# A change to a kernel

A Trainium2 kernel in Tile. Each change is traced through the code before it is run; then its result is given, and at the end why.

## The inputs

From the reference program:

~~~python
D_MODEL = 1024
BATCH = 1
SEQ = 1024
DEPTH = 1
GRID_W = 64
CTX_LEN = 256
MLA_HEADS = 8
QK_NOPE = 128
QK_ROPE = 64
V_DIM = 128
Q_LORA = 384
KV_LORA = 256
ROPE_BASE = 10000.0
ROPE_PAIRS = QK_ROPE // 4
Q_BLOCK = 128
ATTN_SCALE = (QK_NOPE + QK_ROPE) ** -0.5
MLA_WIDTH = MLA_HEADS * V_DIM
ML_HEADS = 4
ML_INNER = 1024
ML_HEAD_DIM = ML_INNER // ML_HEADS
QKV_BLOCK = 4
QKV_NBLK = ML_INNER // QKV_BLOCK
CONV_W = 5
CHUNK = 128
N_EXPERTS = 16
EXPERT_FF = 1024
CAP_FACTOR = 2
EPS = 1e-6
IN_SIZES = (Q_LORA, KV_LORA, QK_ROPE, ML_INNER, ML_INNER, D_MODEL, D_MODEL)
IN_DIM = Q_LORA + KV_LORA + QK_ROPE + 2 * ML_INNER + 2 * D_MODEL
kernel_name = "hybrid_mla_mlstm_ec_moe_dit"
~~~

The reference program's inputs, by name, type and shape:

~~~text
x: float32 [1, 1024, 1024]
c: float32 [1, 1024]
ctx: float32 [1, 256, 1024]
c_ctx: float32 [1024]
w_mod: float32 [1, 1024, 6144]
b_mod: float32 [1, 6144]
norm1: float32 [1, 1024]
w_in: float32 [1, 1024, 4800]
q_norm: float32 [1, 384]
w_uq: float32 [1, 384, 1536]
kv_norm: float32 [1, 256]
w_ukv: float32 [1, 256, 2048]
conv_w: float32 [1, 5, 1024]
conv_b: float32 [1, 1024]
w_qblk: float32 [1, 256, 4, 4]
w_kblk: float32 [1, 256, 4, 4]
w_vblk: float32 [1, 256, 4, 4]
w_gate: float32 [1, 3072, 16]
b_gate: float32 [1, 16]
ml_norm: float32 [1, 1024]
ml_skip: float32 [1, 1024]
w_out: float32 [1, 1024, 1024]
norm2: float32 [1, 1024]
w_router: float32 [1, 1024, 16]
w_e_gate: float32 [1, 16, 1024, 1024]
w_e_up: float32 [1, 16, 1024, 1024]
w_e_down: float32 [1, 16, 1024, 1024]
final_norm: float32 [1024]
~~~

## The kernel

This version passes the check below. Parts that the changes do not touch are left out, as marked.

~~~python
from contextlib import ExitStack
import numpy as np
import concourse.bass as bass
import concourse.tile as tile
from concourse import mybir
import concourse._compat as _compat
def _quiet(msg, *args, **kwargs):
    kwargs.pop("level", None)
_compat.warn_once_per_call_stack = _quiet
_compat.log.warn_once_per_call_stack = _quiet
try:
    bass.log.warn_once_per_call_stack = _quiet
# ... lines 13 to 21 left out
PSUM = bass.MemoryType.PSUM
DRAM = bass.MemoryType.DRAM
P = 128
D = 1024
T = 1024
TC = 256
TA = T + TC
# ... lines 29 to 31 left out
NE = 16
SCALE = (128 + 64) ** -0.5
SEGS = [(0, 512), (512, 512), (1024, 256)]
# ... lines 35 to 44 left out
U_, WK_, KEEP_, FL_, WI_ = 3, 8, 9, 10, 11
N_EARLY, N_LATE, N_HI = 5, 6, 4
N_RAW = N_EARLY + N_LATE
def rows_bcast(ap, n, offset=0):
    return bass.AP(tensor=ap.tensor, offset=ap.offset + offset, ap=[[0, P], [1, n]])
def body(tc, A, out, dbg=None, upto=99):
    nc = tc.nc
    dbg = dbg or {}
    V, S, G, TE = nc.vector, nc.scalar, nc.gpsimd, nc.tensor
    def dump(name, src, dst=None):
        if name in dbg:
            nc.sync.dma_start(dbg[name] if dst is None else dst(dbg[name]), src)
    def mm(o, l, r, start, stop):
        TE.matmul(o, l, r, start=start, stop=stop, skip_group_check=True)
    def split(hi, lo, raw):
        S.copy(hi, raw)
        V.tensor_sub(lo, raw, hi)
    es = ExitStack()
    cp = es.enter_context(tc.tile_pool(name="consts", bufs=1))
    dr = es.enter_context(tc.tile_pool(name="dram", bufs=1, space=DRAM))
# ... lines 65 to 67 left out
    kpe_d = dr.tile([2, P, TA], F32, name="kpe_d")
# ... lines 69 to 81 left out
    ones = cp.tile([P, P], F32, name="ones")
    V.memset(ones, 1.0)
    sq_q = cp.tile([P, 8], F32, name="sq_q")
# ... lines 85 to 88 left out
    def rstd_from(pool, dst, ss, n, tags=None):
# ... lines 90 to 93 left out
        V.tensor_scalar(v, ss, 1.0 / n, EPS, op0=ALU.mult, op1=ALU.add)
# ... lines 95 to 97 left out
        V.scalar_tensor_tensor(v, v, -0.5, t, op0=ALU.mult, op1=ALU.mult)
        V.scalar_tensor_tensor(dst, v, 1.5, t, op0=ALU.add, op1=ALU.mult)
    def rstd_dve(pool, dst, ss, n):
        w = dst.shape[1]
        v = pool.tile([P, w], F32, name=f"rv{w}", bufs=2)
        t = pool.tile([P, w], F32, name=f"rt{w}", bufs=2)
        y = pool.tile([P, w], F32, name=f"ry{w}", bufs=2)
        V.tensor_scalar(v, ss, 1.0 / n, EPS, op0=ALU.mult, op1=ALU.add)
        V.tensor_scalar(y.bitcast(I32), v.bitcast(I32), -0.5, float(0x5f3759df), op0=ALU.mult, op1=ALU.add)
        for k in range(3):
            V.tensor_mul(t, v, y)
            V.scalar_tensor_tensor(t, t, -0.5, y, op0=ALU.mult, op1=ALU.mult)
            V.scalar_tensor_tensor(dst if k == 2 else y, t, 1.5, y, op0=ALU.add, op1=ALU.mult)
# ... lines 111 to 120 left out
    hT = [[hpool.tile([P, 8, n], F32R, name=f"hT{s}_{i}") for i, (o, n) in enumerate(SEGS)] for s in range(2)]
    pw_ = tc.tile_pool(name="pw", bufs=1, reuse_waits="tile")
    pw = pw_.__enter__()
    psm_ = tc.tile_pool(name="psm", bufs=1, space=PSUM, reuse_waits="tile")
    psm = psm_.__enter__()
    whi, wlo = {}, {}
    def load_w(b):
        w = pw.tile([P, 8, P], F32, name="wraw", bufs=2)
        nc.sync.dma_start(w, A["win"][b])
        hi = pw.tile([P, 8, P], F32R, name="whi", bufs=2)
        lo = pw.tile([P, 8, P], F32R, name="wlo", bufs=2)
        split(hi, lo, w)
        whi[b], wlo[b] = hi, lo
    def proj(b, si):
        o, n = SEGS[si]
        ps = psm.tile([P, 512], F32, name="mm", bufs=4)
        for k in range(8):
            mm(ps[:, :n], whi[b][:, k, :], hT[0][si][:, k, :], k == 0, False)
            mm(ps[:, :n], whi[b][:, k, :], hT[1][si][:, k, :], False, False)
            mm(ps[:, :n], wlo[b][:, k, :], hT[0][si][:, k, :], False, k == 7)
        return ps[:, :n]
    with tc.tile_pool(name="p0", bufs=1) as p0, tc.tile_pool(name="ps0", bufs=1, space=PSUM) as ps0:
# ... lines 143 to 150 left out
        def turn_x(si, d, dst):
            for c, dg in enumerate(diag[si]):
                mm(dst[:, c * P:(c + 1) * P], xs[SEGS[si][0] // P + c][:, d * P:(d + 1) * P], dg, True, True)
        diag = {}
        def norms(si):
            o, n = SEGS[si]
            tiles = range(o // P, (o + n) // P)
            ss = p0.tile([P, len(tiles)], F32, name=f"ss{len(tiles)}", bufs=2)
            for c, i in enumerate(tiles):
                jk = p0.tile([P, D], BF16, name="jkx", bufs=1)
                S.activation(jk, xs[i], AF.Square, accum_out=ss[:, c:c + 1])
            rstd_dve(p0, ss, ss, D)
            diag[si] = []
            for c, i in enumerate(tiles):
                dg = p0.tile([P, P], F32, name="dg", bufs=5)
                V.tensor_scalar(dg, ident, ss[:, c:c + 1], None, op0=ALU.mult)
                diag[si].append(dg)
        for i in range(4):
            load_x(i)
        for c in range(2):
            for q in range(2):
# ... lines 172 to 174 left out
                S.copy(sbc[c][:, q * 512:(q + 1) * 512], tp)
        norms(0)
        for d in range(8):
            tp = ps0.tile([P, 512], F32, name="tp", bufs=2)
            turn_x(0, d, tp)
            S.copy(xT[:, d, :], tp)
        mps = [ps0.tile([2, 512], F32, name="mps", bufs=2) for n in range(2)]
        for k in range(8):
            wt = p0.tile([P, D], F32, name="wm", bufs=4)
            nc.sync.dma_start(wt, A["wmod_s"][k * P:(k + 1) * P])
            for c in range(2):
                jk = p0.tile([P, D], BF16, name="jk", bufs=1)
                V.scalar_tensor_tensor(jk, wt, 1.0, sbc[c], op0=ALU.mult, op1=ALU.mult, accum_out=b1[:, k, c:c + 1])
# ... lines 188 to 191 left out
        with tc.issue_after(last.ins):
            load_w(0)
            load_x(4)
            load_x(5)
        for n in range(2):
            S.copy(mrow[:, n * 512:(n + 1) * 512], mps[n])
# ... lines 198 to 200 left out
        V.tensor_tensor(a1, mt, col("bmod", 8, 8)[:, :, None].to_broadcast([P, 8, 2]), op=ALU.add)
        V.scalar_tensor_tensor(a1, a1, 1.0, col("norm1", 0, 8)[:, :, None].to_broadcast([P, 8, 2]),
                               op0=ALU.add, op1=ALU.mult)
        V.tensor_tensor(b1, b1, col("bmod", 0, 8)[:, :, None].to_broadcast([P, 8, 2]), op=ALU.add)
        def hidden(si, d, src):
            n, kind = SEGS[si][1], 0 if si < 2 else 1
# ... lines 207 to 218 left out
        load_w(1)
        load_x(8)
        load_x(9)
        for si in (1, 2):
            norms(si)
            for d in range(8):
                tp = ps0.tile([P, 512], F32, name="tp", bufs=2)
                turn_x(si, d, tp)
                hidden(si, d, tp[:, :SEGS[si][1]])
    if "hT" in dbg:
        for si, (o, n) in enumerate(SEGS):
            for s in range(2):
                nc.sync.dma_start(dbg["hT"][s][:, :, o:o + n], hT[s][si].bitcast(F32))
    xca = xcpool.tile([P, 8, T], F32, name="xca")
    xc = [xca[:, b, :] for b in range(8)]
    with ExitStack() as s1:
        ps1 = s1.enter_context(tc.tile_pool(name="ps1", bufs=1, space=PSUM, reuse_waits="tile"))
        pa_ = tc.tile_pool(name="pa", bufs=1, reuse_waits="tile")
        p1 = pa_.__enter__()
# ... lines 238 to 246 left out
        for b in range(8):
            bt = p1.tile([P, 3, P], F32, name="bt", bufs=2)
            nc.sync.dma_start(bt, A["bdT"][b])
            wps = ps1.tile([P, 512], F32, name="tr", bufs=4)
# ... lines 251 to 256 left out
        for b in range(8):
            if b > 0:
                load_w(b)
# ... lines 260 to 263 left out
            for si, (o, n) in enumerate(SEGS):
                ps = proj(b, si)
                S.copy(xm[:, off[si]:off[si] + n], ps)
            cv = p1.tile([P, TA + 4], F32, name="cv", bufs=2)
            cw = lambda w: col("convw", b * 5 + w)
            V.tensor_scalar(cv, xm[:, 0:TA + 4], cw(0), col("convb", b), op0=ALU.mult, op1=ALU.add)
            for w in range(1, 5):
                V.scalar_tensor_tensor(cv, xm[:, w:w + TA + 4], cw(w), cv, op0=ALU.mult, op1=ALU.add)
# ... lines 272 to 274 left out
            for x in range(2):
                vk = p1.tile([P, 10, P], F32, name=f"vk{x}", bufs=2)
                for q in range(0, 10, 3):
                    m = min(3, 10 - q)
                    tr = ps1.tile([P, 3, 144], F32, name="tr", bufs=4)
# ... lines 280 to 291 left out
        gate_prep(tc, A, pg, ps1, gacc, gat, rows_d, ident, ones)
# ... lines 293 to 295 left out
        p1 = pa_.__enter__()
        sb = p1.tile([P, D], F32, name="sb")
        for k in range(0, 8, 4):
            tr = ps1.tile([P, 512], F32, name="tr", bufs=4)
            for c in range(4):
                TE.transpose(tr[:, c * P:(c + 1) * P], sil[:, k + c, 0:1].to_broadcast([P, P]), ident)
            S.copy(sb[:, k * P:(k + 4) * P], tr)
        for j in range(8):
            sz = p1.tile([P, T], F32, name="sz", bufs=2)
            for w in (2, 0, 1):
                b = 14 + 8 * w + j
                load_w(b)
                if w < 2:
                    sg = p1.tile([P, T], F32, name="sg", bufs=2)
                for si in range(2):
                    o, n = SEGS[si]
                    ps = proj(b, si)
                    if w == 2:
                        S.activation(sz[:, o:o + n], ps, AF.Sigmoid)
                    else:
                        S.activation(sg[:, o:o + n], ps, AF.Sigmoid)
                        if w == 0:
                            V.tensor_mul(sg[:, o:o + n], sg[:, o:o + n], sz[:, o:o + n])
                if w == 0:
                    nc.sync.dma_start(g2_d[j], sg)
                if w == 1:
                    nc.sync.dma_start(g1_d[j], sg)
            for jj in range(4 * j, 4 * j + 4):
                wt = p1.tile([P, D], F32, name="wt", bufs=2)
                nc.sync.dma_start(wt, A["wmod_b"][jj * P:(jj + 1) * P])
                jk = p1.tile([P, D], F32, name="jk", bufs=1)
                V.scalar_tensor_tensor(jk, wt, 1.0, sb, op0=ALU.mult, op1=ALU.mult, accum_out=bcols[:, jj:jj + 1])
        V.tensor_add(bcols, bcols, col("bmod", 16, 32))
        V.tensor_scalar(bcols[:, 16:24], bcols[:, 16:24], 1.0, None, op0=ALU.add)
        V.tensor_mul(bcols[:, 16:24], bcols[:, 16:24], col("norm2", 0, 8))
        pa_.__exit__(None, None, None)
        pa_ = tc.tile_pool(name="pb", bufs=1, reuse_waits="tile")
        p1 = pa_.__enter__()
        qlp = tc.tile_pool(name="qlat", bufs=1, side="right", reuse_waits="tile")
        qlpool = qlp.__enter__()
        qh = qlpool.tile([P, 3, T], F32R, name="qh")
        ql = qlpool.tile([P, 3, T], F32R, name="ql")
        wqp = tc.tile_pool(name="wq", bufs=1, side="right", reuse_waits="tile")
        wq = wqp.__enter__()
        wqr = [wq.tile([P, 2, 3, P], F32, name="wqr")]
        wpr = wq.tile([P, 3, 512], F32, name="wpr")
        perm = p1.tile([P, P], F32, name="perm")
        nc.sync.dma_start(perm, A["perm"])
        ropek = []
        for si in range(2):
            ropek.append(p1.tile([P, 2, 512], F32, name="ropek", bufs=2))
            o, n = SEGS[si]
            nc.sync.dma_start(ropek[si], A["rope_k"][:, :, o:o + n])
        sums = [p1.tile([P, 512], F32, name="sqs", bufs=2) for si in range(2)]
        for j in range(3):
            load_w(8 + j)
            for si in range(2):
                o, n = SEGS[si]
                ps = proj(8 + j, si)
                if j == 0:
                    S.activation(sums[si], ps, AF.Square)
                else:
                    sq = p1.tile([P, 512], F32, name="lsq", bufs=1)
                    S.activation(sq, ps, AF.Square)
                    V.tensor_add(sums[si], sums[si], sq)
                t = p1.tile([P, 512], F32, name="kt", bufs=2)
                S.activation(t, ps, AF.Copy, scale=col("qnorm", j))
# ... lines 363 to 394 stand in the diff
        def kv_out(si, kr, sq):
            o, n = SEGS[si]
            m = n // P
            kss = ps1.tile([P, 512], F32, name="tr", bufs=4)
            for i in range(m):
                mm(kss[:, i:i + 1], sq[:, i * P:(i + 1) * P], ones[:, 0:1], True, True)
            rs = p1.tile([P, m], F32, name=f"kvrs{m}", bufs=1)
            rstd_dve(p1, rs, kss[:, :m], 256)
            rb = ps1.tile([P, 512], F32, name="tr", bufs=4)
            for i in range(m):
                mm(rb[:, i * P:(i + 1) * P], rs[:, i:i + 1].to_broadcast([P, P]), ident, True, True)
            for j in range(2):
                V.tensor_mul(kr[:, j, :n], kr[:, j, :n], rb[:, :n])
                hi = p1.tile([P, 512], F32R, name="lhi", bufs=2)
                lo = p1.tile([P, 512], F32R, name="llo", bufs=2)
                split(hi[:, :n], lo[:, :n], kr[:, j, :n])
                nc.gpsimd.dma_start(kvlat_d[0][:, j, o:o + n], hi[:, :n].bitcast(F32))
                nc.gpsimd.dma_start(kvlat_d[1][:, j, o:o + n], lo[:, :n].bitcast(F32))
        for si, (o, n) in enumerate(SEGS):
# ... lines 414 to 419 stand in the diff
                    sq = p1.tile([P, 512], F32, name="sqs", bufs=2)
                    S.activation(sq[:, :n], ps, AF.Square)
                else:
                    sq1 = p1.tile([P, 512], F32, name="lsq", bufs=1)
                    S.activation(sq1[:, :n], ps, AF.Square)
# ... lines 425 to 431 stand in the diff
    hp.__exit__(None, None, None)
    p4a_ = tc.tile_pool(name="p4a", bufs=1, reuse_waits="tile")
    ml = Mlstm(tc, A, p4a_.__enter__(), xc, gat, vk_d, g2_d, rows_d, ident, col, rstd_dve)
    with tc.tile_pool(name="pq", bufs=1, reuse_waits="tile") as p1, \
            tc.tile_pool(name="psq", bufs=1, space=PSUM, reuse_waits="tile") as ps1:
        wqr.append(p1.tile([P, 6, 3, P], F32, name="wqr"))
        nc.sync.dma_start(wqr[1], A["wuq_n"][:, 2:8])
        ropeq = p1.tile([P, 8, 2, 64], F32, name="ropeq")
        def cut(h):
            hi = wq.tile([P, 3, P], F32R, name="wqh", bufs=2)
            lo = wq.tile([P, 3, P], F32R, name="wql", bufs=2)
            split(hi, lo, wqr[0][:, h] if h < 2 else wqr[1][:, h - 2])
            return hi, lo
        def queries(h):
            hi, lo = parts.pop(h)
            if h + 1 < HEADS:
                parts[h + 1] = cut(h + 1)
            for si in range(2):
                o, n = SEGS[si]
                ps = ps1.tile([P, 512], F32, name="mm", bufs=5)
                for k in range(3):
                    mm(ps, hi[:, k, :], qh[:, k, o:o + n], k == 0, False)
                    mm(ps, hi[:, k, :], ql[:, k, o:o + n], False, False)
                    mm(ps, lo[:, k, :], qh[:, k, o:o + n], False, k == 2)
                rh = p1.tile([P, 512], F32R, name="rh", bufs=4)
                rl = p1.tile([P, 512], F32R, name="rl", bufs=4)
                split(rh, rl, ps)
                nc.gpsimd.dma_start(qn_d[h, 0][:, o:o + n], rh.bitcast(F32))
                stored = nc.gpsimd.dma_start(qn_d[h, 1][:, o:o + n], rl.bitcast(F32))
            return stored
        def turned(i):
            ps = ps1.tile([P, 512], F32, name="mm", bufs=5)
# ... lines 464 to 468 left out
            t = p1.tile([P, 512], F32, name="kt", bufs=2)
            t2 = p1.tile([P, 512], F32, name="kt2", bufs=2)
# ... lines 471 to 473 left out
            for x in range(4):
                s0, s1 = 16 * x, 16 * (x ^ 1)
                V.tensor_mul(t2.rearrange("p (h f) -> p h f", f=64)[:, :, s0:s0 + 16], ph[:, :, s1:s1 + 16],
                             ropeq[:, i, 1:2, s0:s0 + 16].to_broadcast([P, 8, 16]))
            V.tensor_add(t, t, t2)
            hl = p1.tile([P, 8, 2, 64], F32R, name="qhl", bufs=2)
            tv = t.rearrange("p (h f) -> p h f", f=64)
            S.copy(hl[:, :, 0, :], tv)
            done = V.tensor_sub(hl[:, :, 1, :], tv, hl[:, :, 0, :])
            return hl, done
        def rest(i, hl):
            c = slice(i * P, (i + 1) * P)
            qp = p1.tile([P, 8, P], F32R, name="qp", bufs=2)
            for g in range(2):
                tr = ps1.tile([P, 512], F32, name="tr", bufs=3)
                for x in range(4):
                    TE.transpose(tr[:, x * P:(x + 1) * P],
                                 hl[:, 4 * g + x].rearrange("p a f -> p (a f)").bitcast(F32), ident)
                S.copy(qp[:, 4 * g:4 * g + 4, :], tr.rearrange("p (h n) -> p h n", n=P))
            return nc.gpsimd.dma_start(qp_d[:, :, c].rearrange("h p n -> p h n"), qp.bitcast(F32))
        parts = {0: cut(0)}
        nc.sync.dma_start(ropeq, A["rope_q"])
        before = None
        for h in range(HEADS):
            stored = queries(h)
            if h == 0:
                wph = p1.tile([P, 3, 512], F32R, name="wph")
                wpl = p1.tile([P, 3, 512], F32R, name="wpl")
                split(wph, wpl, wpr)
            with tc.issue_after(stored.ins):
                if h in (0, 3):
                    ml.context(h // 3, nc.gpsimd)
                if h in (1, 4):
                    ml.rows(h // 3, nc.gpsimd)
            if h > 0:
                hl, _ = turned(h - 1)
                if before is not None:
                    rest(h - 2, before)
# ... lines 512 to 522 stand in the diff
        ml.latent(0, nc.gpsimd)
        ml.latent(1, nc.gpsimd)
    wqp.__exit__(None, None, None)
    qlp.__exit__(None, None, None)
    dump("bcols", bcols)
    dump("sq_q", sq_q)
    if "xc" in dbg:
        for b in range(8):
            nc.sync.dma_start(dbg["xc"][b][:, :T], xc[b])
    dump("gat", gat)
    if "lat" in dbg:
        with tc.tile_pool(name="dbg", bufs=1) as dp:
            for nm, t in (("qn", qn_d.rearrange("h s p n -> (h s) p n")), ("qp", qp_d), ("kvlat", kvlat_d.rearrange("s p a b -> s p (a b)")), ("kp", kpe_d), ("g2", g2_d), ("g1", g1_d)):
                for j in range(t.shape[0]):
                    x = dp.tile([P, t.shape[2]], F32, name="dbg" + nm)
                    nc.sync.dma_start(x, t[j])
                    nc.sync.dma_start(dbg[nm][j], x)
    kvp = tc.tile_pool(name="kvp", bufs=1, side="right", reuse_waits="tile")
    kvpool = kvp.__enter__()
    with ExitStack() as s4:
        p4 = s4.enter_context(tc.tile_pool(name="p4", bufs=1, reuse_waits="tile"))
        ps4 = s4.enter_context(tc.tile_pool(name="ps4", bufs=1, space=PSUM, reuse_waits="tile"))
        ml.start(p4, ps4, (0, 1))
        ml.context(2)
        ml.context(3)
        ml.walk((0, 1))
        ml.rows(2)
        ml.rows(3)
        ml.masks(2)
        ml.masks(3)
        ml.latent(2)
        ml.latent(3)
        ml.begin((2, 3))
        ml.start(p4, ps4, (2, 3))
        ml.readouts((0, 1))
        kv = [kvpool.tile([P, 2, TA], F32R, name=f"kv{s}") for s in range(2)]
        kpe = [kvpool.tile([P, TA], F32R, name=f"kpe{s}") for s in range(2)]
        with tc.issue_after(ml.loaded.ins):
            for x in range(2):
                nc.sync.dma_start(kv[x].bitcast(F32), kvlat_d[x])
                nc.sync.dma_start(kpe[x].bitcast(F32), kpe_d[x])
        ml.walk((2, 3))
        ml.readouts((2, 3))
# ... lines 566 to 568 left out
    if "yml" in dbg:
        for b in range(8):
            nc.sync.dma_start(dbg["yml"][b], xc[b])
# ... lines 572 to 575 left out
    attention(tc, A, xc, qn_d, qp_d, kv, kpe, g1_d, ident, sq_q)
    kvp.__exit__(None, None, None)
    if "m" in dbg:
        for b in range(8):
            nc.sync.dma_start(dbg["m"][b], xc[b])
# ... lines 581 to 584 left out
    with tc.tile_pool(name="keep", bufs=1, reuse_waits="tile") as kp, \
            tc.tile_pool(name="early", bufs=1, reuse_waits="tile") as early:
# ... lines 587 to 590 left out
        merge(tc, A, xca, bcols, g2row, aff, thr, W, h2_d, acc_d, ident, rstd_dve, dump)
# ... lines 592 to 596 left out
        moe(tc, A, out, g2row, aff, thr, W, h2_d, acc_d, ident, rstd_dve, dump)
    es.close()
class Weights:
    def __init__(self, nc, A, early, n_early):
        self.nc, self.A, self.early, self.n_early = nc, A, early, n_early
        self.late, self.n_late, self.hi = None, 0, None
        self.raw, self.parts = {}, {}
        self.loaded = self.cut = 0
    def load(self, upto):
        while self.loaded < min(upto, 12 * NE):
            j = self.loaded
            if self.late is None and j >= self.n_early:
# ... lines 609 to 615 left out
    def buffer(self, j):
        r = j % (self.n_early + self.n_late)
        early = self.late is None or r < self.n_early
        p, n, nm = (self.early, self.n_early, "raw_e") if early else (self.late, self.n_late, "raw_l")
        return p.tile([P, 2, D], F32, name=nm, bufs=n)
    def split(self, upto):
        while self.cut < min(upto, 12 * NE):
            j = self.cut
            self.load(j + 1)
            w = self.raw.pop(j)
            hi = self.hi.tile([P, 2, D], F32R, name="hi", bufs=N_HI)
            lo = self.hi.tile([P, 2, D], F32R, name="lo", bufs=N_HI)
            self.nc.scalar.copy(hi, w)
            self.nc.vector.tensor_sub(lo, w, hi)
            self.parts[j] = hi, lo
            self.cut += 1
class Largest:
    def __init__(self, nc, pool, psum, ident):
        self.nc, self.pool, self.psum, self.ident, self.best = nc, pool, psum, ident, None
    def bitonic(self, x, y, s=64):
        V = self.nc.vector
# ... lines 637 to 644 left out
    def both(self, a, b):
# ... lines 646 to 648 left out
    def add(self, cols, tag):
        nc, V, n, m = self.nc, self.nc.vector, cols.shape[1], 64
        tr = self.psum.tile([P, 512], F32, name="so", bufs=1)
# ... lines 652 to 665 left out
        while n > NE:
            n //= 2
            tr = self.psum.tile([P, 512], F32, name="so", bufs=1)
            nc.tensor.matmul(tr[:n, :P], self.ident[:2 * n, n:2 * n], d, start=True, stop=True, skip_group_check=True)
            d = self.bitonic(*self.both(d[:n], tr[:n, :P]))
        return d
    def keep(self, d):
        if self.best is not None:
            d = self.bitonic(*self.both(d, self.best))
        self.best = self.pool.tile([NE, P], F32, name="best", bufs=2)
        self.nc.vector.tensor_copy(self.best, d)
    def last(self, d, dst):
        x, _ = self.both(d, self.best)
        self.nc.vector.tensor_reduce(dst, x, axis=AX.X, op=ALU.min)
def merge(tc, A, xca, bcols, g2row, aff, thr, W, h2_d, acc_d, ident, rstd, dump):
    nc = tc.nc
    V, S, G, TE = nc.vector, nc.scalar, nc.gpsimd, nc.tensor
    def mm(o, l, r, start, stop):
        TE.matmul(o, l, r, start=start, stop=stop, skip_group_check=True)
    with tc.tile_pool(name="p6", bufs=1, reuse_waits="tile") as p6, tc.tile_pool(name="ps6", bufs=1, space=PSUM, reuse_waits="tile") as ps6:
        wh, wl = [], []
        for k in range(0, 8, 2):
            w = W.early.tile([P, 2, D], F32, name="raw_e", bufs=W.n_early)
            nc.sync.dma_start(w, A["wout"][k * P:(k + 2) * P].rearrange("(a p) d -> p a d", p=P))
            for a in range(2):
                wh.append(p6.tile([P, D], F32R, name=f"wh{k + a}"))
                wl.append(p6.tile([P, D], F32R, name=f"wl{k + a}"))
                S.copy(wh[k + a], w[:, a, :])
                V.tensor_sub(wl[k + a], w[:, a, :], wh[k + a])
        M, X, H = {}, {}, {}
        def prep(i):
            c = slice(i * P, (i + 1) * P)
            mh = p6.tile([P, 8, P], F32R, name="mh", bufs=2)
            ml = p6.tile([P, 8, P], F32R, name="ml", bufs=2)
            S.copy(mh, xca[:, :, c])
            V.tensor_sub(ml, xca[:, :, c], mh)
            M[i] = mh, ml
# ... lines 703 to 708 left out
        for r in range(4):
            for q in range(2):
                tr = ps6.tile([P, 512], F32, name="tr", bufs=2)
# ... lines 712 to 714 left out
                S.copy(rows[r][:, q * 512:(q + 1) * 512], tr)
        g1r, sh2, a2, _ = rows
        def project(i, between):
            c = slice(i * P, (i + 1) * P)
            mh, ml = M[i]
# ... lines 720 to 723 left out
            for hf in range(2):
                o = slice(hf * 512, hf * 512 + 512)
                ps = ps6.tile([P, 512], F32, name="mm", bufs=3)
                for k in range(8):
                    mm(ps, mh[:, k, :], wh[k][:, o], k == 0, False)
                    mm(ps, ml[:, k, :], wh[k][:, o], False, False)
# ... lines 730 to 744 left out
        def route(i):
            u, rs = H[i]
            uT = p6.tile([P, 8, P], F32, name="hT", bufs=1)
            for q in range(2):
                tr = ps6.tile([P, 512], F32, name="tr", bufs=2)
# ... lines 750 to 752 left out
                S.copy(uT[:, 4 * q:4 * q + 4, :], tr.rearrange("p (a b) -> p a b", b=P))
# ... lines 754 to 757 left out
            S.copy(ls, lp)
# ... lines 759 to 762 left out
            V.scalar_tensor_tensor(a, lt, rs, shr, op0=ALU.mult, op1=ALU.add)
            V.reduce_max(mx[:, 0:1], a, axis=AX.X)
            V.tensor_scalar(mx[:, 0:1], mx[:, 0:1], -1.0, None, op0=ALU.mult)
            S.activation(a, a, AF.Exp, bias=mx[:, 0:1], accum_out=mx[:, 1:2])
            V.reciprocal(mx[:, 1:2], mx[:, 1:2])
            V.tensor_scalar(a, a, mx[:, 1:2], None, op0=ALU.mult)
        def store_h(i):
            u, rs = H[i]
            V.scalar_tensor_tensor(u, u, rs, sh2, op0=ALU.mult, op1=ALU.add)
# ... lines 772 to 777 left out
        S.copy(shr, lt)
# ... lines 779 to 781 left out
        for i in range(8):
# ... lines 783 to 785 left out
            if i in (4, 6):
                top.keep(top.add(cols({4: 0, 6: 4}[i], i), f"so{i}"))
            if i >= 2:
                W.load(i - 1)
        with tc.high_priority():
            route(7)
            d = top.add(cols(6, 8), "so8")
        with tc.issue_after(top.sorted.ins):
# ... lines 794 to 796 left out
def moe(tc, A, out, g2row, aff, thr, W, h2_d, acc_d, ident, rstd, dump):
    nc = tc.nc
    V, S, G, TE = nc.vector, nc.scalar, nc.gpsimd, nc.tensor
    def mm(o, l, r, start, stop):
        TE.matmul(o, l, r, start=start, stop=stop, skip_group_check=True)
    with ExitStack() as st:
        p7 = st.enter_context(tc.tile_pool(name="p7", bufs=1, reuse_waits="tile"))
        ps7 = st.enter_context(tc.tile_pool(name="ps7", bufs=1, space=PSUM, reuse_waits="tile"))
        W.late, W.n_late, W.hi = p7, N_LATE, p7
# ... lines 806 to 808 left out
        tr = ps7.tile([P, 512], F32, name="tr", bufs=2)
        mm(tr[:, :NE], thr.to_broadcast([NE, P]), ident[:NE, :NE], True, True)
        tb = p7.tile([P, NE], F32, name="tb")
        V.tensor_copy(tb, tr[:, :NE])
        tb = tb[:, None, :].to_broadcast([P, 8, NE])
# ... lines 814 to 818 left out
        V.tensor_tensor(mk[:, :, 0, :], aff, tb, op=ALU.is_gt)
        V.tensor_tensor(mk[:, :, 1, :], aff, tb, op=ALU.is_equal)
        tr = ps7.tile([P, 512], F32, name="tr", bufs=2)
# ... lines 822 to 829 left out
        V.scalar_tensor_tensor(pre[:, 0:8], pre[:, 0:8], 1.0, tt[:, 0], op0=ALU.add, op1=ALU.add)
        V.tensor_mul(pre[:, 0:8], pre[:, 0:8], mk)
        slot = p7.tile([P, 8, NE], F32, name="slot")
        V.scalar_tensor_tensor(slot, pre[:, 0:8, 0, :], -1.0, pre[:, 0:8, 1, :], op0=ALU.add, op1=ALU.add)
# ... lines 834 to 836 left out
        rest = p7.tile([P, 8, NE], F32, name="rest")
# ... lines 838 to 840 left out
        V.tensor_sub(rest, aff, aux[:, :, :, 2])
        V.tensor_copy(aux[:, :, :, 3], rest)
        V.tensor_sub(rest, rest, aux[:, :, :, 3])
        V.tensor_copy(aux[:, :, :, 4], rest)
        gat, idx, xg, xsT, hid = {}, {}, {}, {}, {}
        def pick(e):
# ... lines 847 to 849 left out
            ap = ps7.tile([P, 512], F32, name="tr", bufs=2)
# ... lines 851 to 856 left out
            V.scalar_tensor_tensor(idx[e], ax[:, 0:1], 128.0, ax[:, 1:2], op0=ALU.mult, op1=ALU.add)
# ... lines 858 to 864 left out
        def turn(src, hi, lo, q):
            tr = ps7.tile([P, 512], F32, name="tr", bufs=2)
# ... lines 867 to 869 left out
            S.copy(hi[:, 4 * q:4 * q + 4, :], t3)
            V.tensor_sub(lo[:, 4 * q:4 * q + 4, :], t3, hi[:, 4 * q:4 * q + 4, :])
# ... lines 872 to 875 left out
        def products(j, ps, l, start, stop):
            W.split(j + N_HI)
            W.load(j + N_RAW)
            wh, wl = W.parts.pop(j)
# ... lines 880 to 897 left out
        with tc.issue_after(picked.ins):
            W.split(N_HI)
        pick(1)
        for e in range(NE):
            j = 12 * e
            hd = [p7.tile([P, 8, P], F32R, name=x, bufs=1) for x in ("hh", "hl")]
            hs = []
            for hf in range(2):
# ... lines 906 to 912 left out
                hs.append(act(*ps))
            py = [ps7.tile([P, 512], F32, name=f"py{o}", bufs=1) for o in range(2)]
            if e + 1 < NE:
# ... lines 916 to 922 left out
                for o in range(2):
                    c = slice(o * 512, o * 512 + 512)
                    V.scalar_tensor_tensor(y[:, c], py[o], gat[e], g2row[:, c], op0=ALU.mult, op1=ALU.mult)
                G.indirect_dma_start(out=acc_d, out_offset=bass.IndirectOffsetOnAxis(ap=idx[e][:, :1], axis=0),
                                     in_=y, in_offset=None, compute_op=ALU.add)
# ... lines 928 to 935 left out
            for m in range(4):
                x = W.buffer(12 * NE + m)
                nc.sync.dma_start(x, acc_d[2 * m * P:2 * (m + 1) * P].rearrange("(a p) d -> p a d", p=P))
                xs.append(x)
# ... lines 940 to 946 left out
            def scale(m):
                V.tensor_add(rs[:, 4 * m:4 * m + 4], ss[:, 8 * m:8 * m + 8:2], ss[:, 8 * m + 1:8 * m + 8:2])
                rstd(p7, rs[:, 4 * m:4 * m + 4], rs[:, 4 * m:4 * m + 4], D)
                for i in range(4 * m, 4 * m + 4):
                    x = xs[i // 2][:, i % 2, :]
                    V.scalar_tensor_tensor(x, x, rs[:, i:i + 1], fn, op0=ALU.mult, op1=ALU.mult)
                    stores.append(nc.sync.dma_start(out[i * P:(i + 1) * P], x))
            W.split(12 * NE)
            parts = [W.parts.pop(j + 8 + q) for q in range(4)]
            z = p7.tile([P, D], F32, name="h", bufs=2)
            zs = p7.tile([P, 3], F32, name="zs")
            for o in range(2):
# ... lines 959 to 970 left out
                V.scalar_tensor_tensor(z[:, c], py[o], gat[e], g2row[:, c], op0=ALU.mult, op1=ALU.mult)
# ... lines 972 to 975 left out
            V.scalar_tensor_tensor(z, z, zs[:, 2:3], fn, op0=ALU.mult, op1=ALU.mult)
            own = G.indirect_dma_start(out=out, out_offset=bass.IndirectOffsetOnAxis(ap=idx[e][:, :1], axis=0),
                                       in_=z, in_offset=None)
            for st in stores:
                tc.add_manual_dep(own.ins, st.ins.name, mybir.DependencyInfo(mybir.DependencyClass.Sync, mybir.DependencyReason.DATA),
                                  reason="the last expert's tokens are overwritten")
def attention(tc, A, xc, qn_d, qp_d, kv, kpe, g1_d, ident, sq_q):
    nc = tc.nc
    V, S, G, TE = nc.vector, nc.scalar, nc.gpsimd, nc.tensor
    def mm(o, l, r, start, stop):
        TE.matmul(o, l, r, start=start, stop=stop, skip_group_check=True)
    def split(hi, lo, raw):
        S.copy(hi, raw)
        V.tensor_sub(lo, raw, hi)
    with tc.tile_pool(name="p5", bufs=1, reuse_waits="tile") as p5, tc.tile_pool(name="ps5", bufs=1, space=PSUM, reuse_waits="tile") as ps5:
        vh, vl, K, Q, PT, RS, TH = {}, {}, {}, {}, {}, {}, {}
        def v_proj(pair):
            w = p5.tile([P, 2, 256], F32, name="wv")
            nc.sync.dma_start(w, A["wukv_v"][pair])
            hi = p5.tile([P, 2, 256], F32R, name="wvh")
            lo = p5.tile([P, 2, 256], F32R, name="wvl")
            split(hi, lo, w)
            def part(n):
                ps = ps5.tile([P, 512], F32, name="s", bufs=5)
                for c in range(2):
                    t = slice((2 * n + c) * P, (2 * n + c + 1) * P)
                    o = ps[:, c * 256:(c + 1) * 256]
                    for k in range(2):
                        mm(o, kv[0][:, k, t], hi[:, k, :], k == 0, False)
                        mm(o, kv[1][:, k, t], hi[:, k, :], False, False)
                        mm(o, kv[0][:, k, t], lo[:, k, :], False, k == 1)
                vh[pair, n] = p5.tile([P, 2, 256], F32R, name="vh", bufs=6)
                vl[pair, n] = p5.tile([P, 2, 256], F32R, name="vl", bufs=6)
                split(vh[pair, n], vl[pair, n], ps.rearrange("p (a b) -> p a b", a=2))
            return [lambda n=n: part(n) for n in range(5)]
        def k_proj(h):
            w = p5.tile([P, 2, P], F32, name="wk")
            nc.sync.dma_start(w, A["wukv_k"][h])
            hi = p5.tile([P, 2, P], F32R, name="wkh")
            lo = p5.tile([P, 2, P], F32R, name="wkl")
            split(hi, lo, w)
            K[h] = [p5.tile([P, TA], F32R, name=x, bufs=2) for x in ("kh", "kl")]
            def part(o, n):
                ps = ps5.tile([P, 512], F32, name="s", bufs=5)
                for k in range(2):
                    mm(ps[:, :n], hi[:, k, :], kv[0][:, k, o:o + n], k == 0, False)
                    mm(ps[:, :n], hi[:, k, :], kv[1][:, k, o:o + n], False, False)
                    mm(ps[:, :n], lo[:, k, :], kv[0][:, k, o:o + n], False, k == 1)
                split(K[h][0][:, o:o + n], K[h][1][:, o:o + n], ps[:, :n])
            return [lambda o=o, n=n: part(o, n) for o, n in SEGS]
        def q_load(g):
# ... lines 1027 to 1033 left out
            Q[g].append(g1)
            RS[g] = p5.tile([P, 4, 4], F32, name="rs", bufs=3)
        def scores(g, qi):
# ... lines 1037 to 1044 left out
            for si, (o, n) in enumerate(SEGS):
# ... lines 1046 to 1049 left out
                mm(ps[:, :n], qp[:, c], kpe[0][:, o:o + n], False, False)
                mm(ps[:, :n], qp[:, c], kpe[1][:, o:o + n], False, True)
                V.reduce_max(mx[:, si:si + 1], ps[:, :n], axis=AX.X)
                pss.append(ps)
            V.reduce_max(mx[:, 3:4], mx[:, 0:3], axis=AX.X)
            nb = p5.tile([P, 1], F32, name="nb", bufs=4)
            V.tensor_scalar(nb, mx[:, 3:4], sq_q[:, i:i + 1], -1.0, op0=ALU.mult, op1=ALU.mult)
            for si, (o, n) in enumerate(SEGS):
                S.activation(pt[:, o:o + n], pss[si][:, :n], AF.Exp, bias=nb, scale=sq_q[:, i:i + 1],
                             accum_out=RS[g][:, qi, si:si + 1])
            PT[g, qi] = pt
        def turn(g, kb):
            tr = ps5.tile([P, 512], F32, name="tr", bufs=2)
# ... lines 1063 to 1066 left out
            split(th, tl, tr)
            TH[g, kb] = th, tl
        def values(g, kb, pv):
            h = g // 2
            vc = slice((h % 2) * P, (h % 2 + 1) * P)
            th, tl = TH.pop((g, kb))
# ... lines 1073 to 1081 left out
            tr = ps5.tile([P, 512], F32, name="tr", bufs=2)
# ... lines 1083 to 1088 left out
        NG = 2 * HEADS
# ... lines 1090 to 1100 left out
        for g in range(NG):
# ... lines 1102 to 1108 left out
            late = v_proj(g // 4 + 1) if g % 4 == 3 and g + 1 < NG else []
            pv = ps5.tile([P, 512], F32, name="pv", bufs=1)
            done = 0
            for kb in range(10):
                if kb + LA < 10:
                    turn(g, kb + LA)
                while done < len(fill) * (kb + 1) // 10:
                    fill[done]()
                    done += 1
                values(g, kb, pv)
                if kb == 9:
                    for f in fill[done:]:
# ... lines 1121 to 1124 left out
            for f in late:
                f()
            finish(g, pv)
class Mlstm:
    def __init__(self, tc, A, pa, xc, gat, vk_d, g2_d, rows_d, ident, col, rstd):
        self.tc, self.A, self.pa, self.xc, self.gat = tc, A, pa, xc, gat
        self.vk_d, self.g2_d, self.rows_d, self.ident, self.col, self.rstd = vk_d, g2_d, rows_d, ident, col, rstd
        self.va, self.kt, self.X, self.qT, self.ha, self.C, self.seen = {}, {}, {}, {}, {}, {}, set()
# ... lines 1133 to 1138 left out
        return self.gat[:, k, c:c + 1]
    def mm(self, o, l, r, start, stop):
        self.tc.nc.tensor.matmul(o, l, r, start=start, stop=stop, skip_group_check=True)
    def part(self, h, w, a, b, queue=None):
        nc, pa = self.tc.nc, self.pa if w == "c" else self.pb
        queue = queue or nc.sync
        k = pa.tile([P, b - a, 256], F32, name="k" + w, bufs=2)
        queue.dma_start(k, self.vk_d[1][h][:, a:b, :])
        v = pa.tile([P, b - a, 257], F32, name="v" + w, bufs=2)
        self.loaded = queue.dma_start(v[:, :, :256], self.vk_d[0][h][:, a:b, :])
        nc.gpsimd.memset(v[:, :, 256:257], 1.0)
        for n in range(a, b):
            self.kt[h, n], self.va[h, n] = k[:, n - a, :], v[:, n - a, :]
    def context(self, h, queue=None):
        self.part(h, "c", 8, 10, queue)
    def latent(self, h, queue=None):
        self.part(h, "l", 0, 8, queue)
    def rows(self, h, queue=None):
        for d in range(2):
            X = self.X[h, d] = self.pa.tile([P, 8, P], F32, name="X", bufs=4)
            (queue or self.tc.nc.sync).dma_start(X, rows_bcast(self.rows_d[d, h], T))
    def masks(self, h):
        nc = self.tc.nc
        for d in range(2):
            X = self.X[h, d]
            nc.vector.tensor_add(X, X, self.mask[:, d:d + 1, :].to_broadcast([P, 8, P]))
    def begin(self, pair, psum=None):
# ... lines 1166 to 1172 stand in the diff
            self.features(h)
    def walk(self, pair):
        for j in range(2, 10):
            for h in pair:
                for d in range(2):
                    self.step(h, d, j)
    def readouts(self, pair):
        for h in pair:
            self.readout(h)
    def features(self, h):
        nc, p4, ps4, mm = self.tc.nc, self.p4, self.ps4, self.mm
        V, S, G, TE = nc.vector, nc.scalar, nc.gpsimd, nc.tensor
        A, gc, qT, X, xc, va, kt, ha, C, seen = (self.A, self.g, self.qT, self.X, self.xc, self.va, self.kt, self.ha,
                                                 self.C, self.seen)
        qT[h] = p4.tile([P, 2, T], F32, name="qT", bufs=2)
        kT = p4.tile([P, 2, T], F32, name="kT")
        for x in range(2):
            b = 2 * h + x
            for q in range(2):
                o = slice(q * 512, q * 512 + 512)
                for y in range(2):
                    ps = ps4.tile([P, 512], F32, name="mm", bufs=2)
                    mm(ps, self.wb[:, b, y, :], xc[b][:, o], True, True)
                    S.activation((qT[h], kT)[y][:, x, o], ps, AF.Copy, scale=(1.0, 1.0 / 16)[y])
        for q in range(2):
            st = ps4.tile([P, 4, P], F32, name="st", bufs=1)
            for c in range(4):
# ... lines 1200 to 1202 left out
            for d in range(2):
                e = X[h, d][:, 4 * q:4 * q + 4, :]
                for c in range(4):
                    n = 4 * q + c
                    S.activation(e[:, c, :], e[:, c, :], AF.Exp, bias=gc(U_, d, h, ORDER[d].index(n)))
                V.tensor_mul(e, e, st)
    def step(self, h, d, j, psum=None):
        nc, mm = self.tc.nc, self.mm
        if j >= 2:
            p4, ps4 = self.p4, self.ps4
        V, S, G, TE = nc.vector, nc.scalar, nc.gpsimd, nc.tensor
        A, gc, qT, X, xc, va, kt, ha, C, seen = (self.A, self.g, self.qT, self.X, self.xc, self.va, self.kt, self.ha,
                                                 self.C, self.seen)
        n = ORDER[d][j]
        if j >= 2:
# ... lines 1218 to 1220 left out
            for x in range(2):
                mm(pi[:, :257], qT[h][:, x, n * P:(n + 1) * P], C[h, d][:, x, :], x == 0, x == 1)
            po = ps4.tile([P, 512], F32, name="ab", bufs=3)
            mm(po[:, :257], X[h, d][:, n, :], va[h, n], True, True)
            t = p4.tile([P, 257], F32, name="tb", bufs=4)
            S.activation(t, pi[:, :257], AF.Copy, scale=gc(WI_, d, h, j))
            V.tensor_add(t, t, po[:, :257])
            r = p4.tile([P, 1], F32, name="r", bufs=6)
            V.tensor_scalar(r, t[:, 256:257], -1.0, gc(FL_, d, h, j), op0=ALU.mult, op1=ALU.max)
            V.tensor_max(r, r, t[:, 256:257])
            V.reciprocal(r, r)
            if (h, n) in seen:
                V.scalar_tensor_tensor(ha[h][:, n, :], t[:, :256], r, ha[h][:, n, :], op0=ALU.mult, op1=ALU.add)
            else:
                S.activation(ha[h][:, n, :], t[:, :256], AF.Copy, scale=r)
            seen.add((h, n))
        if j < 9:
            vw = self.pa.tile([P, 257], F32, name="vw", bufs=4)
            S.activation(vw, va[h, n], AF.Copy, scale=gc(WK_, d, h, j))
            Cn = self.pa.tile([P, 2, 257], F32, name="C", bufs=8)
            if psum:
                cps = [psum.tile([P, 512], F32, name="mm", bufs=5)[:, :257] for x in range(2)]
            else:
                both = self.ps4.tile([P, 2, 512], F32, name="c", bufs=1)[:, :, :257]
                cps = [both[:, x, :] for x in range(2)]
            for x in range(2):
                mm(cps[x], kt[h, n][:, x * P:(x + 1) * P], vw, True, True)
            if j == 0:
                V.tensor_copy(Cn[:, 0, :], cps[0])
# ... lines 1250 to 1260 stand in the diff
        A, gc, qT, X, xc, va, kt, ha, C, seen = (self.A, self.g, self.qT, self.X, self.xc, self.va, self.kt, self.ha,
                                                 self.C, self.seen)
        ss = p4.tile([P, 8], F32, name="ss", bufs=2)
        for n in range(8):
            jk = p4.tile([P, 256], BF16, name="jk", bufs=1)
            S.activation(jk, ha[h][:, n, :], AF.Square, accum_out=ss[:, n:n + 1])
        self.rstd(p4, ss, ss, 256)
        for n in range(8):
            V.tensor_scalar(ha[h][:, n, :], ha[h][:, n, :], ss[:, n:n + 1], None, op0=ALU.mult)
        for x in range(2):
            b = 2 * h + x
            g2 = p4.tile([P, T], F32, name="g2", bufs=1)
            nc.sync.dma_start(g2, self.g2_d[b])
            for q in range(2):
                o = q * 512
                xs = p4.tile([P, 512], F32, name="xs", bufs=1)
                S.activation(xs, xc[b][:, o:o + 512], AF.Copy, scale=self.col("mlskip", b))
                tr = ps4.tile([P, 512], F32, name="mm", bufs=2)
                for c in range(4):
                    TE.transpose(tr[:, c * P:(c + 1) * P], ha[h][:, 4 * q + c, x * P:(x + 1) * P], self.ident)
                V.scalar_tensor_tensor(xs, tr, self.col("mlnorm", b), xs, op0=ALU.mult, op1=ALU.add)
                V.tensor_mul(xc[b][:, o:o + 512], xs, g2[:, o:o + 512])
def gate_prep(tc, A, pool, psum, gacc, gat, rows_d, ident, ones):
    nc = tc.nc
    V, S, G, TE = nc.vector, nc.scalar, nc.gpsimd, nc.tensor
    def g4(k):
# ... lines 1287 to 1291 left out
    I, LF, B, U, BT, MP, MX, M, WK, KEEP, FL, TMP = range(12)
    for k, c in ((I, 0), (TMP, 4)):
        V.tensor_copy(g4(k)[:, 2:10, 0, :], gacc[:, 0:8, c:c + 4])
        V.tensor_copy(g4(k)[:, 0:2, 0, :], gacc[:, 8:10, c:c + 4])
        for j, i in enumerate(ORDER[1]):
            V.tensor_copy(g4(k)[:, j, 1, :], gacc[:, i, 8 + c:12 + c])
    f = gat[:, TMP, :]
    V.scalar_tensor_tensor(gat[:, LF, :], f, -1.0, f, op0=ALU.mult, op1=ALU.max)
# ... lines 1300 to 1302 left out
    bps = psum.tile([P, 512], F32, name="tr", bufs=4)
# ... lines 1304 to 1306 left out
    TE.matmul(bps[:, 80:160], ones, gat[:, LF, :], start=True, stop=True, skip_group_check=True)
# ... lines 1308 to 1311 left out
    ups = psum.tile([P, 512], F32, name="tr", bufs=4)
    cm = []
    for d in range(2):
# ... lines 1315 to 1326 left out
        cm.append(w[0][:, o:o + P])
    mps = psum.tile([P, 512], F32, name="tr", bufs=4)
# ... lines 1329 to 1342 left out
    tps = psum.tile([P, 512], F32, name="tr", bufs=4)
    tps2 = psum.tile([P, 512], F32, name="tr", bufs=4)
    for d in range(2):
# ... lines 1346 to 1348 left out
        V.tensor_scalar(mr[:, 1, :], mr[:, 0, :], -1.0, None, op0=ALU.mult)
# ... lines 1350 to 1361 left out
def consts():
# ... lines 1363 to 1379 left out
    sw = np.concatenate([np.arange(16, 32), np.arange(16), np.arange(48, 64), np.arange(32, 48)])
    perm = np.zeros((P, P), np.float32)
    for h in range(2):
        perm[64 * h + sw, 64 * h + np.arange(64)] = 1.0
    c["perm"] = perm
    c["rope_k"] = np.ascontiguousarray(np.stack([np.concatenate([cos.T] * 2), np.concatenate([sin.T] * 2)], 1))
    c["rope_q"] = np.ascontiguousarray(np.stack([cos, sin], 1).reshape(8, P, 2, 64).transpose(1, 0, 2, 3))
    return c
def arrange(inp):
    f = {k: np.asarray(v) for k, v in inp.items()}
    ca = np.ascontiguousarray
    A = {"x": f["x"][0], "ctx": f["ctx"][0]}
# ... lines 1392 to 1404 left out
    q, kv, kr, xm, z, ga, gb = np.split(w, np.cumsum([384, 256, 64, 1024, 1024, 1024]), axis=1)
    wp = np.concatenate([xm, q, kv, kr, kr, z, ga, gb], 1)
# ... lines 1407 to 1439 left out
    A = {k[3:]: nc.dram_tensor(k, v.shape, mybir.dt.from_np(v.dtype), kind="ExternalInput").ap()
         for k, v in arrays.items()}
# ... lines 1442 to 1446 left out
~~~

## The check

Each version is built for the chip and then run in the instruction-level simulator with its race detector on. The run must end, and the outputs must be finite and agree with the reference within bounds. A version can fail by a data race, a semaphore race, a deadlock, NaN or inf, wrong values, a read of memory that it has not written, or a refusal by the build. The simulator fills memory that was never written with NaN and refuses most reads of bytes that still belong to an earlier tile. Tile gives a tile its slot at its first write; tiles of one tag take their slots in the order in which the code first writes them, while other ready work may be reordered; a deadlock over slots is found when the kernel is built.

## Change 1, to the kernel above

~~~diff
--- before.py
+++ after.py
@@ -363,32 +363,6 @@
                 split(qh[:, j, o:o + n], ql[:, j, o:o + n], t)
         nc.sync.dma_start(wqr[0], A["wuq_n"][:, 0:2])
         nc.sync.dma_start(wpr, A["wuq_p"])
-        load_w(13)
-        for si, (o, n) in enumerate(SEGS):
-            ps = proj(13, si)
-            if si == 0:
-                qss = ps1.tile([P, 8], F32, name="tr", bufs=4)
-                for i in range(8):
-                    mm(qss[:, i:i + 1], sums[i // 4][:, (i % 4) * P:(i % 4 + 1) * P], ones[:, 0:1], True, True)
-                rstd_dve(p1, sq_q, qss, 384)
-                V.tensor_scalar(sq_q, sq_q, SCALE, None, op0=ALU.mult)
-            t = p1.tile([P, 512], F32, name="kt", bufs=2)
-            S.copy(t[:, :n], ps)
-            if si < 2:
-                tb = ropek[si]
-                sw = ps1.tile([P, 512], F32, name="tr", bufs=4)
-                mm(sw, perm, t, True, True)
-                t2 = p1.tile([P, 512], F32, name="lsq", bufs=1)
-                V.tensor_mul(t2, sw, tb[:, 1, :])
-                V.tensor_mul(t, t, tb[:, 0, :])
-                V.tensor_add(t, t, t2)
-            hi = p1.tile([P, 512], F32R, name="lhi", bufs=2)
-            lo = p1.tile([P, 512], F32R, name="llo", bufs=2)
-            split(hi[:, :n], lo[:, :n], t[:, :n])
-            nc.gpsimd.dma_start(kpe_d[0][:, o:o + n], hi[:, :n].bitcast(F32))
-            nc.gpsimd.dma_start(kpe_d[1][:, o:o + n], lo[:, :n].bitcast(F32))
-            if "kpe" in dbg:
-                nc.sync.dma_start(dbg["kpe"][:, o:o + n], t[:, :n])
         load_w(11)
         load_w(12)
         late = []
@@ -414,6 +388,12 @@
             kr = p1.tile([P, 2, 512], F32, name="ropek", bufs=2)
             for j in range(2):
                 ps = proj(11 + j, si)
+                if si == 0 and j == 0:
+                    qss = ps1.tile([P, 8], F32, name="tr", bufs=4)
+                    for i in range(8):
+                        mm(qss[:, i:i + 1], sums[i // 4][:, (i % 4) * P:(i % 4 + 1) * P], ones[:, 0:1], True, True)
+                    rstd_dve(p1, sq_q, qss, 384)
+                    V.tensor_scalar(sq_q, sq_q, SCALE, None, op0=ALU.mult)
                 if late:
                     kv_out(*late.pop())
                 if j == 0:
@@ -425,7 +405,28 @@
                     V.tensor_add(sq[:, :n], sq[:, :n], sq1[:, :n])
                 S.activation(kr[:, j, :n], ps, AF.Copy, scale=col("kvnorm", j))
             late.append((si, kr, sq))
-        kv_out(*late.pop())
+        load_w(13)
+        for si, (o, n) in enumerate(SEGS):
+            ps = proj(13, si)
+            if si == 0:
+                kv_out(*late.pop())
+            t = p1.tile([P, 512], F32, name="kt", bufs=2)
+            S.copy(t[:, :n], ps)
+            if si < 2:
+                tb = ropek[si]
+                sw = ps1.tile([P, 512], F32, name="tr", bufs=4)
+                mm(sw, perm, t, True, True)
+                t2 = p1.tile([P, 512], F32, name="lsq", bufs=1)
+                V.tensor_mul(t2, sw, tb[:, 1, :])
+                V.tensor_mul(t, t, tb[:, 0, :])
+                V.tensor_add(t, t, t2)
+            hi = p1.tile([P, 512], F32R, name="lhi", bufs=2)
+            lo = p1.tile([P, 512], F32R, name="llo", bufs=2)
+            split(hi[:, :n], lo[:, :n], t[:, :n])
+            nc.gpsimd.dma_start(kpe_d[0][:, o:o + n], hi[:, :n].bitcast(F32))
+            nc.gpsimd.dma_start(kpe_d[1][:, o:o + n], lo[:, :n].bitcast(F32))
+            if "kpe" in dbg:
+                nc.sync.dma_start(dbg["kpe"][:, o:o + n], t[:, :n])
         pa_.__exit__(None, None, None)
     psm_.__exit__(None, None, None)
     pw_.__exit__(None, None, None)
@@ -512,11 +513,11 @@
                 before = hl
         hl, done = turned(7)
         rest(6, before)
-        with tc.issue_after(done.ins):
+        stored = rest(7, hl)
+        begun = ml.begin((0, 1), ps1)
+        with tc.issue_after(begun.ins):
             ml.masks(0)
             ml.masks(1)
-        stored = rest(7, hl)
-        ml.begin((0, 1), ps1)
     p4b_ = tc.tile_pool(name="p4b", bufs=1, reuse_waits="tile")
     ml.pb = p4b_.__enter__()
     with tc.issue_after(stored.ins):
@@ -1166,7 +1167,8 @@
         for j in range(2):
             for h in pair:
                 for d in range(2):
-                    self.step(h, d, j, psum)
+                    done = self.step(h, d, j, psum)
+        return done
     def start(self, p4, ps4, pair):
         self.p4, self.ps4 = p4, ps4
         for h in pair:
@@ -1250,11 +1252,12 @@
                 S.copy(Cn[:, 1, :], cps[1])
             elif psum:
                 for x in range(2):
-                    V.scalar_tensor_tensor(Cn[:, x, :], C[h, d][:, x, :], gc(KEEP_, d, h, j), cps[x],
-                                           op0=ALU.mult, op1=ALU.add)
+                    done = V.scalar_tensor_tensor(Cn[:, x, :], C[h, d][:, x, :], gc(KEEP_, d, h, j), cps[x],
+                                                  op0=ALU.mult, op1=ALU.add)
             else:
-                V.scalar_tensor_tensor(Cn, C[h, d], gc(KEEP_, d, h, j), both, op0=ALU.mult, op1=ALU.add)
+                done = V.scalar_tensor_tensor(Cn, C[h, d], gc(KEEP_, d, h, j), both, op0=ALU.mult, op1=ALU.add)
             C[h, d] = Cn
+            return done if j > 0 else None
     def readout(self, h):
         nc, p4, ps4, mm = self.tc.nc, self.p4, self.ps4, self.mm
         V, S, G, TE = nc.vector, nc.scalar, nc.gpsimd, nc.tensor
~~~

### Trace

1. The diff, hunk by hunk.
 - Hunk 1 deletes the block-13 work (`load_w(13)`, `proj(13, si)`, `qss`, the rotation, the `kpe_d` stores) from its place before `load_w(11)`.
 - Hunk 2 puts the `qss`/`sq_q` computation into the kv loop, at `si == 0 and j == 0`. It touches PSUM tag "tr", `sums` (tag "sqs") and the `rstd_dve` tags.
 - Hunk 3 puts the block-13 work after the kv loop, with the last `kv_out` inside it at `si == 0`. It touches tags "whi", "wlo", "wraw", "mm", "kt", "lsq", "lhi", "llo", "tr" and reads `ropek[si]`.
 - Hunk 4 moves `rest(7, hl)` and `ml.begin((0, 1), ps1)` ahead of the masks, which are now queued behind `begun.ins`.
 - Hunks 5 and 6 make `begin` and `step` return an instruction.

2. Hunk 2, `sums`. Two tiles are made by `p1.tile([P, 512], F32, name="sqs", bufs=2)`, which fills both slots. The kv loop makes its own `sq = p1.tile([P, 512], F32, name="sqs", bufs=2)` at j = 0. Does that write need a slot whose reader comes later? The eight `mm(qss[:, i:i + 1], sums[i // 4]...)` read columns 0..511 of each half, and now stand after `proj(11, 0)` and before `S.activation(sq[:, :n], ps, AF.Square)`. They need only `sums` and `ones`, so both slots come free without waiting on anything in the kv loop. The line order closes this one.

3. Hunk 2, `qss` itself. It is [P, 8] F32 in a "tr" slot with bufs=4. Its eight matmuls each carry start=True and each writes its own column once, so clearing bits over the bank harms no finished column. `rstd_dve(p1, sq_q, qss, 384)` reads one PSUM input. After the scaling by `SCALE`, and dumps aside, `sq_q` is next read in `attention`, far later. Legal, and written before it is read.

4. Hunk 3, the table tiles. `ropek` is filled by `ropek.append(p1.tile([P, 2, 512], F32, name="ropek", bufs=2))` for si = 0 and 1, each written by `nc.sync.dma_start(ropek[si], ...)`. Call them R0 and R1; they take both slots of the tag. The kv loop then makes `kr = p1.tile([P, 2, 512], F32, name="ropek", bufs=2)` for si = 0, 1, 2: call them K0, K1, K2. It is the same pool, `p1` = "pb", and the same name.

5. Who last reads R0 and R1? `tb = ropek[si]`, then `V.tensor_mul(t2, sw, tb[:, 1, :])` and `V.tensor_mul(t, t, tb[:, 0, :])`. Before the change these stood ahead of `load_w(11)`, so R0 and R1 had no readers left when K0 was first written. Now they stand after the whole kv loop. A tile's release depends on all its accessors, so K0 cannot take a slot until R0's rotation (or R1's) has run.

6. Is that only a delay, with the rotation able to run ahead of K0's write? The rotation for si = 0 needs `t`, copied from `proj(13, 0)`, which needs `whi[13]` and `wlo[13]`. `load_w` makes these with `name="whi", bufs=2` and `name="wlo", bufs=2`. The slots hold blocks 11 and 12 after `load_w(11)` and `load_w(12)`. So block 13 waits for block 11's release, which needs its last readers: the matmuls of `proj(11, 2)`.

7. Can `proj(11, 2)` run without K0? Its output is `psm.tile([P, 512], F32, name="mm", bufs=4)`. First writes in the kv loop, in code order, are:
 - trip si = 0: `proj(11, 0)` and `proj(12, 0)`, two slots;
 - trip si = 1: `proj(11, 1)` and `proj(12, 1)`, slots three and four;
 - trip si = 2: `proj(11, 2)`, the fifth tile, which needs one of those released.
 Each of the four is read by `S.activation(kr[:, j, :n], ps, AF.Copy, scale=col("kvnorm", j))`. For si = 0 that writes K0, for si = 1 it writes K1. None of these writes can be made while R0 and R1 hold both "ropek" slots.

8. The chain is now closed. K0's first write waits for R0 or R1 to be released. R0's release waits for the rotation of si = 0, which waits for `proj(13, 0)`. That waits for `whi[13]`, which waits for `proj(11, 2)`. That waits for an "mm" slot, which waits for the copy into K0 or K1. That is a cycle with no exit.

9. Could the "mm" tiles of the earlier `proj(8 + j, si)` loosen it? They only occupy slots earlier and are drained by `sums`, `lsq` and "kt" work, so at best all four slots are free at the start of the kv loop. That best case is the one used in step 7.

10. Could R1 come free while R0 does not? R1's rotation needs `proj(13, 1)`, which uses the same `whi[13]`. It sits behind the same wait. Reordering of ready work does not help, as none of the members is ready. There is also a second knot on the si = 0 side: `kv_out` of trip 0 is issued in trip 1 and reads K0 through `V.tensor_mul(kr[:, j, :n], ...)`, so it waits as well.

11. Hunk 3, the rest. `kt`, `lhi` and `llo` have two buffers and short lives; `t2` in "lsq" follows the last `sq1`. Matmul `mm(sw, perm, t, True, True)` reads `perm`, written by its load. For si = 2, `t[:, :n]` is written over 256 columns and only those are split and stored. The last `kv_out(*late.pop())` gets trip 2's entry, as trips 0 and 1 were popped in trips 1 and 2. These values would be right if reached.

12. Hunk 4. `rest(6, before)` precedes `rest(7, hl)`, so the two "qp" buffers and the two "qhl" tiles are used in order. `stored` is set before `with tc.issue_after(stored.ins)`. The masks add to `X` for heads 0 and 1, and the printed readers of `X`, in `features` and `step` with j >= 2, come later in `ml.start` and `walk`. `begin` steps j = 0 and 1 only, and the printed part of `step` for j < 9 does not read `X`. No reverse dependence of `begun` on the masks appears.

13. Hunks 5 and 6. The last call of `begin` has j = 1, so with psum the `elif psum` branch sets `done` for x = 1, and without psum the `else` branch sets it. For j = 0 the return is `done if j > 0 else None`, which never evaluates the unbound name. `begun.ins` exists. Tag "C" has bufs=8 and the pair (0, 1) makes 2 × 2 × 2 = 8 tiles, so no slot wait arises there.

14. Weighing. The moves of hunks 4 to 6 hold, and `sums` was moved so that its slots come free in time. The `ropek` tables were not given the same treatment: their readers now follow the three `kr` tiles that share their two slots, and the two-deep "whi" and four-deep "mm" tags prevent block 13 from running early. The cycle holds on every schedule and no wrong value can be produced before it. The forecast is a deadlock over slots, found when the kernel is built.

Verdict before the run: it deadlocks (chance of passing: 3 in 100).

### Result

The version deadlocked.

~~~text
DeadlockException: Deadlock detected!
Tile whi_4030 (needed by I-4032, InstTensorCopy from kernel.py::60) is waiting for a slot of tag 'whi' (without tag= or offset=, a tile's tag is its name) of pool 'pw' (bufs=2); all of that tag's slots are held by whi_3742, whi_3748.
Tile ropek_3752 (needed by I-3804, InstActivation from kernel.py::406) is waiting for a slot of tag 'ropek' (without tag= or offset=, a tile's tag is its name) of pool 'pb' (bufs=2); all of that tag's slots are held by ropek_3526, ropek_3528.
Tile mm_3932 (needed by I-3933, InstMatmult from kernel.py::58) is waiting for a slot of tag 'mm' (without tag= or offset=, a tile's tag is its name) of pool 'psm' (bufs=4); all of that tag's slots are held by mm_3753, mm_3805, mm_3835, mm_3902.
If the tiles on a line above must be live at the same time, raise bufs= for their tag or give some of them another tag.
  line 1446, in kernel: with tile.TileContext(nc) as tc:
~~~

## Trying a fix

Step 8 names this cycle. ropek_3752 is K0, ropek_3526 and ropek_3528 the tables; whi_4030 is block 13, whi_3742 and whi_3748 blocks 11 and 12; mm_3932 is proj(11, 2). A repair must write each table after the kr tiles, beside its rotation, within bufs=2.

~~~diff
--- before.py
+++ after.py
@@ -342,9 +342,4 @@
         perm = p1.tile([P, P], F32, name="perm")
         nc.sync.dma_start(perm, A["perm"])
-        ropek = []
-        for si in range(2):
-            ropek.append(p1.tile([P, 2, 512], F32, name="ropek", bufs=2))
-            o, n = SEGS[si]
-            nc.sync.dma_start(ropek[si], A["rope_k"][:, :, o:o + n])
         sums = [p1.tile([P, 512], F32, name="sqs", bufs=2) for si in range(2)]
         for j in range(3):
@@ -414,5 +409,6 @@
             S.copy(t[:, :n], ps)
             if si < 2:
-                tb = ropek[si]
+                tb = p1.tile([P, 2, 512], F32, name="ropek", bufs=2)
+                nc.sync.dma_start(tb, A["rope_k"][:, :, o:o + n])
                 sw = ps1.tile([P, 512], F32, name="tr", bufs=4)
                 mm(sw, perm, t, True, True)
~~~

K0 and K1 find both slots empty; K2 follows kv_out of trip 0. The tables then take the slots of K1 and K2, whose last readers stand in earlier kv_out calls, so no member waits for block 13. Tags and byte totals are unchanged, and both loads fill all 512 columns. What remains is a fault in the reordered begin and masks, or in left-out lines, that the deadlock hid; that risk looks small. Chance of passing: 90 in 100.

The patched version passed the check.

The pass confirms that writing both tables after the three `kr` tiles cures the fault with no added buffers; hunks 2 to 6 pass with it, but none was tested alone, and the patched version was not run on a chip. The cause's "must write each table after the kr tiles" is too strong: a tag for the tables alone, if space allows, would also break the cycle. Given up is the tables' load ahead of blocks 8 to 12.

## Why change 1 failed

The rule comes from the message: a tile waits while every slot of its tag is held. It decides the case because the tables and `kr` share a tag of two slots. In the kernel before change 1 the tables' readers stood ahead of `load_w(11)`, which protected the shared tag.

On a chip. The build stops while the instructions are being ordered, so no program exists and nothing reaches a chip.

The trace in hindsight. Steps 5 to 8 decided it, and they hold: the message shows the same three tags, with bufs 2, 2 and 4. The patched version settles that the moved `qss` block and hunks 4 to 6, masks and `begun` included, pass together with the repair. Step 12 rested on printed readers of `X` only, as it said, while parts of `step` and `features` are left out. The second knot of step 10, `kv_out` reading K0, hangs from the same cause and goes with it.

To carry over. When a block of readers is moved later, list every tile it reads and check that no tile of the same tag must be first written in between, with every slot of that tag held, while the moved block itself waits, by its data or by the slots of another tag, on work that needs that write.
